# A change to a kernel

A Trainium2 kernel in Tile for eight cores. Each change is traced through the code before it is run; then its result is given, and at the end why.

## The reference

~~~python
import jax, jax.numpy as jnp
from jax import lax
import numpy as np
D_MODEL = 1024
BATCH = 1
SEQ = 256
DEPTH = 2
CHUNK = 64
Q_BLOCK = 128
EPS = 1e-6
N_HEADS = 6
NOPE_DIM = 128
ROPE_DIM = 64
V_DIM = 128
Q_LORA = 384
KV_LORA = 256
ROPE_THETA = 10000.0
ATTN_WIDTH = N_HEADS * V_DIM
POOL_WINDOWS = (2, 4, 8, 16)
N_POOL_GROUPS = len(POOL_WINDOWS)
POOL_GROUP_DIM = 64
POOL_WIDTH = N_POOL_GROUPS * POOL_GROUP_DIM
MIX_WIDTH = ATTN_WIDTH + POOL_WIDTH
IN_COLS = Q_LORA + KV_LORA + ROPE_DIM + POOL_WIDTH
D_FF = 2816
N_EXPERTS = 8
TOP_K = 2
D_FF_EXPERT = 3584
N_DENSE = (DEPTH + 1) // 2
N_MOE = DEPTH // 2
kernel_name = "hybrid_mla_pool_moe_sandwich"
def rms_norm(x, g):
    xf = x.astype(jnp.float32)
    y = xf * lax.rsqrt(jnp.mean(xf * xf, axis=-1, keepdims=True) + EPS)
    return (y * g.astype(jnp.float32)).astype(x.dtype)
def rope_tables(seq):
    inv = 1.0 / (ROPE_THETA ** (jnp.arange(0, ROPE_DIM, 2, dtype=jnp.float32) / ROPE_DIM))
    ang = jnp.arange(seq, dtype=jnp.float32)[:, None] * inv[None, :]
    return jnp.cos(ang), jnp.sin(ang)
def apply_rope(x, cos, sin):
    x1, x2 = jnp.split(x.astype(jnp.float32), 2, axis=-1)
    return jnp.concatenate([x1 * cos - x2 * sin, x2 * cos + x1 * sin], axis=-1).astype(x.dtype)
def chunk_causal_mla(q_nope, q_rope, k_nope, k_rope, v):
    seq = q_nope.shape[1]
    scale = (NOPE_DIM + ROPE_DIM) ** -0.5
    outs = []
    for blk in range(seq // Q_BLOCK):
        q0, q1 = blk * Q_BLOCK, (blk + 1) * Q_BLOCK
        s = (jnp.einsum('bqhd,bkhd->bhqk', q_nope[:, q0:q1], k_nope[:, :q1])
             + jnp.einsum('bqhr,bkr->bhqk', q_rope[:, q0:q1], k_rope[:, :q1])).astype(jnp.float32) * scale
        q_chunk = jnp.arange(q0, q1) // CHUNK
        k_chunk = jnp.arange(q1) // CHUNK
        mask = k_chunk[None, :] <= q_chunk[:, None]
        s = jnp.where(mask[None, None], s, -jnp.inf)
        p = jax.nn.softmax(s, axis=-1).astype(v.dtype)
        outs.append(jnp.einsum('bhqk,bkhd->bqhd', p, v[:, :q1]))
    return jnp.concatenate(outs, axis=1)
def multiscale_pool(u, w, scale):
    b, seq, _ = u.shape
    ug = u.reshape(b, seq, N_POOL_GROUPS, POOL_GROUP_DIM)
    cs = jnp.cumsum(ug.astype(jnp.float32), axis=1)
    cs = jnp.pad(cs, ((0, 0), (1, 0), (0, 0), (0, 0)))
    t = jnp.arange(seq)
    pooled = []
    for g, win in enumerate(POOL_WINDOWS):
        start = jnp.maximum(t + 1 - win, 0)
        sums = cs[:, 1:, g] - jnp.take(cs[:, :, g], start, axis=1)
        cnt = (t + 1 - start).astype(jnp.float32)
        pooled.append(sums / cnt[None, :, None])
    pooled = jnp.stack(pooled, axis=2).astype(u.dtype) - ug
    y = jnp.einsum('bsgc,gcd->bsgd', pooled, w)
    return y.reshape(b, seq, POOL_WIDTH) * scale
def swiglu(h, w_gate, w_up, w_down):
    return (jax.nn.silu(h @ w_gate) * (h @ w_up)) @ w_down
def moe_swiglu(h, w_router, w_gate, w_up, w_down):
    logits = jnp.einsum('bsd,de->bse', h, w_router).astype(jnp.float32)
    top_val, top_idx = lax.top_k(logits, TOP_K)
    gates = jax.nn.softmax(top_val, axis=-1)
    combine = jnp.sum(jax.nn.one_hot(top_idx, N_EXPERTS, dtype=jnp.float32) * gates[..., None],
                      axis=-2).astype(h.dtype)
    out = jnp.zeros_like(h)
    for e in range(N_EXPERTS):
        out = out + combine[..., e:e + 1] * swiglu(h, w_gate[e], w_up[e], w_down[e])
    return out
def setup_float32(seed: int = 0) -> dict:
    key = jax.random.key(0)
    ks = iter(jax.random.split(key, 32))
    f32 = jnp.float32
    def w(shape, fan_in):
        return jax.random.normal(next(ks), shape, f32) * (fan_in ** -0.5)
    def gain(shape):
        return 1.0 + 0.05 * jax.random.normal(next(ks), shape, f32)
    return {
        "x": jax.random.normal(next(ks), (BATCH, SEQ, D_MODEL), f32),
        "attn_pre_g": gain((DEPTH, D_MODEL)),
        "attn_post_g": gain((DEPTH, D_MODEL)),
        "ffn_pre_g": gain((DEPTH, D_MODEL)),
        "ffn_post_g": gain((DEPTH, D_MODEL)),
        "w_in": w((DEPTH, D_MODEL, IN_COLS), D_MODEL),
        "q_norm_g": gain((DEPTH, Q_LORA)),
        "kv_norm_g": gain((DEPTH, KV_LORA)),
        "w_uq": w((DEPTH, Q_LORA, N_HEADS, NOPE_DIM + ROPE_DIM), Q_LORA),
        "w_ukv": w((DEPTH, KV_LORA, N_HEADS, NOPE_DIM + V_DIM), KV_LORA),
        "pool_w": w((DEPTH, N_POOL_GROUPS, POOL_GROUP_DIM, POOL_GROUP_DIM), POOL_GROUP_DIM),
        "pool_scale": gain((DEPTH, POOL_WIDTH)),
        "w_out": w((DEPTH, MIX_WIDTH, D_MODEL), MIX_WIDTH),
        "w_gate_d": w((N_DENSE, D_MODEL, D_FF), D_MODEL),
        "w_up_d": w((N_DENSE, D_MODEL, D_FF), D_MODEL),
        "w_down_d": w((N_DENSE, D_FF, D_MODEL), D_FF),
        "w_router": w((N_MOE, D_MODEL, N_EXPERTS), D_MODEL),
        "w_gate_e": w((N_MOE, N_EXPERTS, D_MODEL, D_FF_EXPERT), D_MODEL),
        "w_up_e": w((N_MOE, N_EXPERTS, D_MODEL, D_FF_EXPERT), D_MODEL),
        "w_down_e": w((N_MOE, N_EXPERTS, D_FF_EXPERT, D_MODEL), D_FF_EXPERT),
    }
def reference_float32(x, attn_pre_g, attn_post_g, ffn_pre_g, ffn_post_g, w_in, q_norm_g, kv_norm_g,
              w_uq, w_ukv, pool_w, pool_scale, w_out, w_gate_d, w_up_d, w_down_d,
              w_router, w_gate_e, w_up_e, w_down_e):
    b, seq, _ = x.shape
    cos, sin = rope_tables(seq)
    splits = [Q_LORA, Q_LORA + KV_LORA, Q_LORA + KV_LORA + ROPE_DIM]
    for l in range(DEPTH):
        h = rms_norm(x, attn_pre_g[l])
        z = h @ w_in[l]
        c_q, c_kv, k_rope, u_pool = jnp.split(z, splits, axis=-1)
        q = jnp.einsum('bsc,chd->bshd', rms_norm(c_q, q_norm_g[l]), w_uq[l])
        q_nope, q_rope = q[..., :NOPE_DIM], q[..., NOPE_DIM:]
        kv = jnp.einsum('bsc,chd->bshd', rms_norm(c_kv, kv_norm_g[l]), w_ukv[l])
        k_nope, v = kv[..., :NOPE_DIM], kv[..., NOPE_DIM:]
        q_rope = apply_rope(q_rope, cos[:, None, :], sin[:, None, :])
        k_rope = apply_rope(k_rope, cos, sin)
        a = chunk_causal_mla(q_nope, q_rope, k_nope, k_rope, v).reshape(b, seq, ATTN_WIDTH)
        p = multiscale_pool(u_pool, pool_w[l], pool_scale[l])
        mix = jnp.concatenate([a, p], axis=-1) @ w_out[l]
        x = x + rms_norm(mix, attn_post_g[l])
        h = rms_norm(x, ffn_pre_g[l])
        if l % 2 == 0:
            i = l // 2
            f = swiglu(h, w_gate_d[i], w_up_d[i], w_down_d[i])
        else:
            i = l // 2
            f = moe_swiglu(h, w_router[i], w_gate_e[i], w_up_e[i], w_down_e[i])
        x = x + rms_norm(f, ffn_post_g[l])
    return x
_drawn_inputs = setup_float32
def setup_float32(seed=0):
    import zlib
    import numpy as np
    out = dict(_drawn_inputs(seed))
    spreads = {}
    factors = {}
    for name, (base, spread) in spreads.items():
        noise = np.random.default_rng([zlib.crc32(name.encode()), seed]).standard_normal(out[name].shape)
        drawn = base * np.exp(spread * noise) if base else spread * noise
        out[name] = __import__('jax').numpy.asarray(drawn.astype(out[name].dtype))
    for name, factor in factors.items():
        out[name] = (out[name] * factor).astype(out[name].dtype)
    return out
def setup_inputs():
    return {k: jnp.asarray(v).astype(jnp.bfloat16) for k, v in setup_float32(0).items()}
def reference(**inputs):
    out = reference_float32(**{k: v.astype(jnp.float32) for k, v in inputs.items()})
    return jax.tree.map(lambda v: v.astype(jnp.bfloat16), out)
~~~

## The kernel

This version passes the check below. Parts that the changes do not touch are left out, as marked.

~~~python
import contextlib
import numpy as np
import concourse.bass as bass
import concourse.tile as tile
from concourse import mybir
BF = mybir.dt.bfloat16
F32 = mybir.dt.float32
F16 = mybir.dt.float16
U32 = mybir.dt.uint32
AF = mybir.ActivationFunctionType
OP = mybir.AluOpType
AX = mybir.AxisListType
# ... lines 13 to 19 stand in the diff
NEG = -1.0e30
def input_shard_spec():
    c8 = ("core_a", "core_b", "hbm")
    return {
        "x": (None, c8, None),
        "w_out": (None, c8, None),
        "w_gate_d": (None, None, c8),
        "w_up_d": (None, None, c8),
        "w_down_d": (None, c8, None),
        "w_gate_e": (None, c8, None, None),
        "w_up_e": (None, c8, None, None),
        "w_down_e": (None, c8, None, None),
    }
def _tables():
# ... lines 34 to 54 left out
    cf = np.zeros((128, 512), np.float32)
    cf[:, 0:128] = qm
    cf[0:64, 128:384] = cosf * SCALE
    cf[64:128, 128:384] = sinf * SCALE
    cf[:, 384:512] = np.arange(128)[None, :]
    pf = np.zeros((8, 128, 76), np.float32)
    pa = np.zeros((8, 128, 768), np.float32)
    t = np.arange(256)
    for c in range(8):
        for h in (0, 64):
            pf[c, h:h + 64, 0:32] = cosf[:, 32 * c:32 * c + 32]
            pf[c, h:h + 64, 32:64] = sinf[:, 32 * c:32 * c + 32]
        pf[c, :, 64] = 1.0 if c < 6 else 0.0
        pf[c, :, 65] = 1.0 if c == 6 else 0.0
        pf[c, :, 66] = 1.0 if c == 7 else 0.0
        pf[c, :, 67 + c] = 1.0
        if c >= 6:
            for half in range(2):
                win = (2, 4, 8, 16)[(c - 6) * 2 + half]
                start = np.maximum(t + 1 - win, 0)
# ... lines 75 to 86 left out
def _body(tc, ins, outs):
# ... lines 88 to 92 left out
    cf_d = nc.inline_tensor(cf_np, name="tab_cf")
    pf_d = nc.inline_tensor(pf_np, name="tab_pf")
    pa_d = nc.inline_tensor(pa_np, name="tab_pa")
    SYNC = mybir.DependencyInfo(mybir.DependencyClass.Sync, mybir.DependencyReason.DATA)
    def after(inst, ev):
        if ev is not None:
            tc.add_manual_dep(inst.ins, ev.ins.name, SYNC, reason="pace")
        return inst
    LNEXP, SILU = "natural_log_exp_and_others", "silu_and_others"
    st = contextlib.ExitStack()
    with st:
        P = st.enter_context(tc.sbuf_pool(name="pers", bufs=1))
# ... lines 105 to 107 left out
        def bank(dt=F32):
            return PS.tile([128, 512 if dt == F32 else 1024], dt, tag="bank", name="bank")
        def ring(pool=None):
            return (pool or GA).tile([128, 12288], BF, tag="ring", name="ring")
        ones = P.tile([128, 128], BF, name="ones")
        nc.vector.memset(ones[:], 1.0)
        epst = P.tile([128, 1], F32, name="epst")
# ... lines 115 to 119 left out
        def warm(n):
            if n > 0:
                sc = bank()
                for _ in range(n):
                    nc.tensor.matmul(sc[:, 0:256], ones[:], fill[:], start=True, stop=True)
        w_in_t = {}
        def load_w_in(l, ev=None):
# ... lines 127 to 132 left out
        def rope_columns(v, ev=None):
            for r in range(2):
                after(nc.gpsimd.tensor_copy(out=v[:, :, 960 + 64 * r:1024 + 64 * r], in_=v[:, :, 640:704]), ev)
                after(nc.gpsimd.tensor_copy(out=v[:, :, 1088 + 64 * r:1120 + 64 * r], in_=v[:, :, 672:704]), ev)
                after(nc.gpsimd.tensor_copy(out=v[:, :, 1120 + 64 * r:1152 + 64 * r], in_=v[:, :, 640:672]), ev)
        xb = P.tile([128, 256], BF, name="xb")
        cb = P.tile([128, 624], BF, name="cb")
        cf = P.tile([128, 512], F32, name="cf")
        qmat = cf[:, 0:128]
        ctab = cf[:, 128:384]
        iota = cf[:, 384:512]
        ident = cb[:, 0:128]
        gnames = ("attn_pre_g", "attn_post_g", "ffn_pre_g", "ffn_post_g")
        grow = P.tile([4, 8, 256], BF, name="grow")
# ... lines 147 to 149 left out
        wsrc = ins["w_in"][0].rearrange("(k p) c -> p k c", p=128)
        nc.sync.dma_start(out=w0[:, :, 384:704], in_=wsrc[:, :, 384:704])
        for q in range(4):
            (nc.scalar if q % 2 == 0 else nc.sync).dma_start(out=xb[q * 32:q * 32 + 32],
                                                             in_=ins["x"][0][:, q * 256:q * 256 + 256])
        nc.scalar.dma_start(out=cf[:, 0:128], in_=cf_d[:, 0:128])
        nc.sync.dma_start(out=cb[:], in_=cb_d[:, :])
        for i, nm in enumerate(gnames):
            nc.gpsimd.dma_start(out=grow[:, 2 * i:2 * i + 2],
                                                           in_=ins[nm].rearrange("l (q j) -> q l j", q=4))
# ... lines 160 to 162 left out
        pid = nc.sync.partition_id()
        head = nc.sync.snap(pid % 6)
        pf = P.tile([128, 76], F32, name="pf")
        nc.sync.dma_start(out=pf[:], in_=pf_d[bass.ds(pid, 1), :, :].rearrange("o p w -> p (o w)"))
        at = {}
        def load_qkv(l, ev=None):
            qg = P.tile([128, 5], BF, name=f"qg{l}")
            after(nc.sync.dma_start(out=qg[:, 0:3], in_=ins["q_norm_g"][l].rearrange("(k p) -> p k", p=128)), ev)
            after(nc.sync.dma_start(out=qg[:, 3:5], in_=ins["kv_norm_g"][l].rearrange("(k p) -> p k", p=128)), ev)
            qgf = P.tile([128, 5], F32, name=f"qgf{l}")
            wuq = P.tile([128, 3, 256], BF, tag="wuq", name=f"wuq{l}")
            after(nc.sync.dma_start(
                out=wuq[:, :, 0:192],
                in_=ins["w_uq"][l].rearrange("(k p) h d -> p k h d", p=128)[:, :, bass.ds(head, 1), :]
                .rearrange("p k o d -> p k (o d)")), ev)
            wkv = P.tile([128, 2, 256], BF, tag="wkv", name=f"wkv{l}")
            after(nc.sync.dma_start(
                out=wkv[:],
                in_=ins["w_ukv"][l].rearrange("(k p) h d -> p k h d", p=128)[:, :, bass.ds(head, 1), :]
                .rearrange("p k o d -> p k (o d)")), ev)
            at["qkv", l] = (wuq, wkv, qgf)
            at["qkv_raw", l] = qg
        def fold_gains(l):
            wuq, wkv, qgf = at["qkv", l]
            fuq = P.tile([128, 3, 256], F16, tag="fuq", name=f"fuq{l}")
            fkv = P.tile([128, 2, 256], F16, tag="fkv", name=f"fkv{l}")
            for k in range(3):
                nc.vector.tensor_scalar(out=fuq[:, k, 0:192], in0=wuq[:, k, 0:192], scalar1=qgf[:, k:k + 1],
                                        scalar2=None, op0=OP.mult)
            for k in range(2):
# ... lines 193 to 222 stand in the diff
            at["rest", l] = wo
# ... lines 224 to 232 stand in the diff
        wdd = dense[:, 5632:8704].rearrange("p (c d) -> p c d", c=3)
        groups = []
        def q_dense(ev):
            after(nc.sync.dma_start(out=wgd, in_=ins["w_gate_d"][0].rearrange("(k p) f -> p k f", p=128)), ev)
            after(nc.sync.dma_start(out=wud, in_=ins["w_up_d"][0].rearrange("(k p) f -> p k f", p=128)), ev)
            after(nc.sync.dma_start(out=wdd[:, 0:2], in_=ins["w_down_d"][0, 0:256].rearrange("(c p) d -> p c d", p=128)), ev)
            after(nc.sync.dma_start(out=wdd[0:96, 2], in_=ins["w_down_d"][0, 256:352]), ev)
        def moe_views(t):
            return (t[:, 0:4096].rearrange("p (k f) -> p k f", k=8),
                    t[:, 4096:8192].rearrange("p (k f) -> p k f", k=8),
                    t[:, 8192:12288].rearrange("p (c d) -> p c d", c=4))
        wgs = ins["w_gate_e"][0, 0].rearrange("(k p) f -> p k f", p=128)
        wus = ins["w_up_e"][0, 0].rearrange("(k p) f -> p k f", p=128)
        wds = ins["w_down_e"][0, 0].rearrange("(c p) d -> p c d", p=128)
        def moe_piece(g, piece, part, ev):
            if piece == 0 and part != 1:
                groups.append(moe_views(ring(GB if g < 4 or g == 6 else GA)))
            a, b, d = groups[g]
            lo, hi = {None: (0, 2), 0: (0, 1), 1: (1, 2)}[part]
            if piece < 8:
# ... lines 253 to 258 left out
                after(nc.sync.dma_start(out=w[:, k, c], in_=src[:, k, g * 512 + c.start:g * 512 + c.stop]), ev)
            else:
                c = slice(512 * lo, 512 * hi)
                after(nc.sync.dma_start(out=d[:, piece - 8, c], in_=wds[:, g * 4 + piece - 8, c]), ev)
        moe_list = [(g, p, None) for g in range(7) for p in range(12)]
        def moe_burst(n, ev):
            while n > 0 and moe_list:
                g, p, part = moe_list.pop(0)
                if part is None and n < 1:
                    moe_list.insert(0, (g, p, 1))
                    part = 0
                n -= 1 if part is None else 0.5
                moe_piece(g, p, part, ev)
        zsend = P.tile([128, 8, 32], F16, name="zsend")
        vp = P.tile([128, 2, 2, 128], F16, name="vp")
        nc.gpsimd.memset(vp[:], 0.0)
        gbt = P.tile([128, 8, 256], BF, name="gbt")
        def gain(i, eng):
            gps = bank()
# ... lines 278 to 282 left out
            else:
                nc.scalar.copy(out=o, in_=gps[:])
        gb = {(nm, l): gbt[:, 2 * i + l] for i, nm in enumerate(gnames) for l in range(2)}
        def coll(dst, src, **kw):
            with tc.collective(replica_groups=G8, shared_outs=[dst], sems=1) as cc:
                (r,) = cc.sems
                inc = cc.remote_dma_broadcast_einops(dst, src, remote_sem=r, **kw)
                cc.wait_inc(r, inc, acquire=[dst])
        def rsqrt_mean(o, tot):
            nc.scalar.activation(out=o, in_=tot, func=AF.Ln, scale=1.0 / 1024, bias=epst[:])
            nc.scalar.activation(out=o, in_=o, func=AF.Exp, scale=-0.5)
        def transposed(h):
            hT = P.tile([128, 2, 4, 32], F16, tag="hT", name="hT")
            pts = [bank(F16) for _ in range(2)]
            for jj in range(2):
                nc.tensor.transpose(pts[jj][:, 0:128], h[:, jj * 128:jj * 128 + 128], idh[:])
            warm(W["tr"])
            nc.scalar.copy(out=hT[:, 0].rearrange("p b c -> p (b c)"), in_=pts[0][:, 0:128])
            ev = nc.vector.tensor_copy(out=hT[:, 1].rearrange("p b c -> p (b c)"), in_=pts[1][:, 0:128])
            return hT, ev
        def jhalf(w, n):
            return w.rearrange("p (q n j) -> p n q j", n=2, q=4)[:, n]
        def summed(recv):
            out_banks = []
            for n in range(2):
                rv = recv[n][:].rearrange("p (b q j) -> p b q j", b=2, q=4)
                pt = bank()
# ... lines 310 to 313 left out
                out_banks.append(pt)
                if n == 0:
                    warm(W["sum"])
            return out_banks
        state = {}
        def residual(recv, gpost, gpre, mid=None):
            pt = summed(recv)
            stat = P.tile([128, 2, 3], F32, tag="stat", name="stat")
            junk = P.tile([128, 256], BF, tag="junk", name="junk")
            junk2 = P.tile([128, 256], F32, tag="junk2", name="junk2")
            u = P.tile([128, 256], F32, tag="u", name="u")
            sp = bank()
            for n in range(2):
                s_ = slice(n * 128, n * 128 + 128)
                nc.vector.tensor_tensor(out=u[:, s_], in0=pt[n][:, 0:128], in1=gpost[:, s_], op=OP.mult)
                nc.scalar.activation(out=junk[:, s_], in_=pt[n][:, 0:128], func=AF.Square, accum_out=stat[:, n, 0:1])
                nc.vector.scalar_tensor_tensor(out=junk2[:, s_], in0=u[:, s_], scalar=2.0, in1=x[:, s_],
                                               op0=OP.mult, op1=OP.mult, accum_out=stat[:, n, 1:2])
                nc.vector.scalar_tensor_tensor(out=junk2[:, s_], in0=u[:, s_], scalar=1.0, in1=u[:, s_],
                                               op0=OP.mult, op1=OP.mult, accum_out=stat[:, n, 2:3])
                warm(W[f"res{n}"])
                nc.tensor.matmul(sp[:, 0:3], qmat, stat[:, n], start=(n == 0), stop=(n == 1))
            if mid is None:
                warm(W["res2"])
            if mid is not None:
                mid[0](u)
                mid[1]()
            r1 = P.tile([128, 1], F32, tag="r1", name="r1")
            ss = P.tile([128, 2], F32, tag="ss", name="ss")
# ... lines 343 to 350 stand in the diff
            nc.vector.scalar_tensor_tensor(out=x[:], in0=u[:], scalar=r1[:], in1=x[:], op0=OP.mult, op1=OP.add)
            h = P.tile([128, 256], F16, tag="h", name="h")
            for n in range(2):
                s_ = slice(n * 128, n * 128 + 128)
                hi = nc.vector.scalar_tensor_tensor(out=h[:, s_], in0=x[:, s_], scalar=r2[:], in1=gpre[:, s_],
                                                    op0=OP.mult, op1=OP.mult)
# ... lines 357 to 369 stand in the diff
                incs = [cc.remote_dma_broadcast_einops(recv[n][:], part[:, n], remote_sem=cc.sems[n],
# ... lines 371 to 424 stand in the diff
            zt = P.tile([128, 4, 8, 32], F16, tag="zt", name="zt")
            zav = zall[:].rearrange("p r (c t) -> p c r t", c=8)
            for ch in range(4):
                nc.vector.tensor_copy(out=zt[:, ch], in_=zav[:, 3 + ch])
            def zb(ch, blk):
                return zt[:, ch - 3, blk * 4:blk * 4 + 4, :].rearrange("p a b -> p (a b)")
            qp = bank()
            for k in range(3):
                nc.tensor.matmul(qp[:, 0:256], fuq[:, k, 0:128], zc(k), start=(k == 0), stop=(k == 2))
            kp = bank()
            for k in range(2):
                nc.tensor.matmul(kp[:, 0:256], fkv[:, k, 0:128], zc(3 + k), start=(k == 0), stop=(k == 1))
            rp = bank()
            for k in range(3):
                nc.tensor.matmul(rp[:, 0:256], fuq[:, k, 128:256], zc(k), start=(k == 0), stop=(k == 2))
            qn = P.tile([128, 256], F16, tag="qn", name="qn")
            nc.scalar.activation(out=qn[:], in_=qp[:, 0:256], func=AF.Copy, scale=SCALE)
            kn = P.tile([128, 256], F16, tag="kn", name="kn")
            nc.scalar.copy(out=kn[:], in_=kp[:, 0:256])
            qr = P.tile([128, 256], F16, tag="qr", name="qr")
            nc.vector.tensor_tensor(out=qr[:], in0=rp[:, 0:256], in1=ctab, op=OP.mult)
            vpp = bank()
            for blk in range(2):
                for k in range(2):
                    nc.tensor.matmul(vpp[:, blk * 128:blk * 128 + 128], zb(3 + k, blk), fkv[:, k, 128:256],
                                     start=(k == 0), stop=(k == 1))
            upp = bank()
            for blk in range(2):
                for k in range(2):
                    nc.tensor.matmul(upp[:, blk * 128:blk * 128 + 128], zb(5 + k, blk), wp[:, k],
                                     start=(k == 0), stop=(k == 1))
            sp2 = {}
            for blk in (1, 0):
                n = 128 if blk == 0 else 256
                sp2[blk] = bank()
                dst = sp2[blk][:, 0:n]
                qs = slice(blk * 128, blk * 128 + 128)
                nc.tensor.matmul(dst, qn[:, qs], kn[:, 0:n], start=True, stop=False)
                nc.tensor.matmul(sp2[blk][:, n - 64:n], cb[0:1, 304:432], cb[0:1, 432:496], start=False, stop=False)
                nc.tensor.matmul(dst, qr[:, qs], zall[:, 0:n // 32, 224:256], start=False, stop=True)
            for h in range(2):
                nc.vector.tensor_copy(
# ... lines 467 to 489 stand in the diff
                    for h in range(2):
                        nc.tensor.matmul(ap[qb][:, 0:128], vp[:, sblk, h, :],
# ... lines 492 to 513 stand in the diff
            if idle is not None:
# ... lines 515 to 520 stand in the diff
        x = P.tile([128, 256], F32, name="x")
        nc.vector.tensor_copy(out=x[:], in_=xb[:])
        idh = P.tile([128, 128], F16, name="idh")
        nc.vector.tensor_copy(out=idh[:], in_=ident)
        warm(W["start"])
        p0 = bank()
        nc.tensor.matmul(p0[:, 0:1], qmat, ss0[:], start=True, stop=True)
        r0 = P.tile([128, 1], F32, tag="r2", name="r0")
        rsqrt_mean(r0[:], p0[:, 0:1])
        tot0 = P.tile([128, 1], F32, tag="tot", name="tot0", bufs=2)
        gain(0, 0)
        warm(W["g0"])
        h = P.tile([128, 256], F16, tag="h", name="h")
        nc.vector.scalar_tensor_tensor(out=h[:], in0=x[:], scalar=r0[:], in1=gb["attn_pre_g", 0], op0=OP.mult, op1=OP.mult)
        hT, _ = transposed(h)
# ... lines 536 to 541 stand in the diff
        def idle0():
            for i in range(1, 4):
                gain(i, 1)
        recv = attention(0, hT, (z0_event, lambda ev: moe_burst(B["a0"], ev)), idle0)
        h, _, _, _ = residual(recv, gb["attn_post_g", 0], gb["ffn_pre_g", 0])
        nc.scalar.preload_act_table_set(SILU)
        hT, ev = transposed(h)
        warm(W["h0"])
        hall = P.tile([128, 8, 256], F16, tag="all", name="hall")
        coll(hall[:], hT[:].rearrange("p a b c -> p (a b c)"), repeat="R p f -> S p R f")
        load_w_in(1, ev)
# ... lines 553 to 555 left out
        moe_burst(B["h0"], ev)
        gT = P.tile([128, 3, 2, 8, 16], BF, tag="gT", name="gT")
        for fc in range(3):
            m = 128 if fc < 2 else 96
            gu = bank()
            for w, o in ((wgd, 0), (wud, 256)):
                for k in range(8):
                    nc.tensor.matmul(gu[0:m, o:o + 256], w[:, k, fc * 128:fc * 128 + m],
                                     hall[:, :, (k % 2) * 128 + (k // 2) * 32:(k % 2) * 128 + (k // 2) * 32 + 32],
                                     start=(k == 0), stop=(k == 7))
            sg = P.tile([128, 512], F32, tag="sg", name="sg")
# ... lines 567 to 581 stand in the diff
        wr = P.tile([128, 8, 8], BF, name="wr")
        after(nc.sync.dma_start(out=wr[:], in_=ins["w_router"][0].rearrange("(k p) e -> p k e", p=128)), e)
        gpk = P.tile([128, 8], BF, name="gpk")
        after(nc.sync.dma_start(out=gpk[:], in_=ins["ffn_pre_g"][1].rearrange("(k p) -> p k", p=128)), e)
        h, _, _, _ = residual(recv, gb["ffn_post_g", 0], gb["attn_pre_g", 1])
        hT, _ = transposed(h)
        wrf = P.tile([128, 8, 8], F32, name="wrf")
        idf = P.tile([128, 128], F32, name="idf")
        lx = P.tile([32, 8], F32, name="lx")
        def logits(t, dst_bank):
            pt = bank()
# ... lines 593 to 597 left out
        def logits_mm(tT, bk):
            for k in range(8):
                nc.tensor.matmul(bk[0:32, 0:8], tT[:, k % 2, k // 2, :], wrf[:, k, :], start=(k == 0), stop=(k == 7))
        def z1_event(ev):
            moe_burst(B["z1"], ev)
            nc.gpsimd.tensor_copy(out=idf[:], in_=ident)
            nc.gpsimd.tensor_tensor(out=wrf[:], in0=wr[:], in1=gpk[:].unsqueeze(2).to_broadcast([128, 8, 8]), op=OP.mult)
        def idle1():
            tT = logits(x, None)
            lb = bank()
            logits_mm(tT, lb)
            nc.vector.tensor_copy(out=lx[:], in_=lb[0:32, 0:8])
        recv = attention(1, hT, (z1_event, lambda ev: moe_burst(B["a1"], ev)), idle1)
# ... lines 611 to 613 left out
        def mid1():
            hold["lb"] = bank()
            logits_mm(hold["tT"], hold["lb"])
        h, hev, r1, r2 = residual(recv, gb["attn_post_g", 1], gb["ffn_pre_g", 1], (mid0, mid1))
        hm = P.tile([128, 4, 2, 256], F16, tag="all", name="hm")
        lg = P.tile([32, 8], F32, name="lg")
        nc.vector.scalar_tensor_tensor(out=lg[:], in0=hold["lb"][0:32, 0:8], scalar=r1[0:32], in1=lx[:], op0=OP.mult, op1=OP.add)
# ... lines 621 to 623 left out
        nc.vector.tensor_tensor(out=gt[:, 0:1], in0=v8[:, 1:2], in1=v8[:, 0:1], op=OP.subtract)
        nc.scalar.activation(out=gt[:, 1:2], in_=gt[:, 0:1], func=AF.Exp, scale=r2[0:32])
# ... lines 626 to 634 left out
        nc.vector.tensor_scalar(out=gt[:, 2:3], in0=gt[:, 1:2], scalar1=1.0, scalar2=None, op0=OP.add)
        gev = nc.vector.tensor_scalar(out=m1[:], in0=iota[0:32, 0:8], scalar1=i8f[:, 1:2], scalar2=gt[:, 1:2], op0=OP.is_equal, op1=OP.mult)
        nc.vector.reciprocal(out=gt[:, 3:4], in_=gt[:, 2:3])
# ... lines 638 to 679 left out
        for half in range(2):
            bk = bank()
# ... lines 682 to 695 left out
        def overflow(ob):
# ... lines 697 to 708 left out
            with tc.For_i(0, 2, 1):
# ... lines 710 to 712 left out
                for half in range(2):
                    bk = bank()
# ... lines 715 to 767 left out
        def gate_up(bk, w, fcs=range(4)):
# ... lines 769 to 777 left out
        def finish_groups():
# ... lines 779 to 781 left out
            for n in range(2):
                yT = P.tile([128, 4, C], BF, tag=f"yT{n}", name=f"yT{n}")
                (nc.vector.tensor_copy if n == 0 else nc.scalar.copy)(
                    out=yT[:].rearrange("p a b -> p (a b)"), in_=yb[n][:, 0:4 * C])
                yt.append(yT)
            return yt
        def turned(yt):
            ys = P.tile([128, 2, 512], BF, tag="zt", name="ys")[0:C]
            for n in range(2):
                tb = bank(BF)
                for q in range(4):
                    nc.tensor.transpose(tb[0:C, q * 128:q * 128 + 128], yt[n][:, q], ident)
                (nc.scalar.copy if n == 0 else nc.vector.tensor_copy)(out=ys[:, n], in_=tb[0:C, 0:512])
            return ys
        prev = None
        for g in range(7):
            wg, wu, wd = groups[g]
            gp = bank()
            gate_up(gp, wg)
            if prev is not None:
                down(g - 1, prev)
            up = [bank(), bank()] if g == 6 else [bank()]
            if g == 6:
                yt = finish_groups()
            gTe = P.tile([128, 4, C], BF, tag="gTe", name="gTe", bufs=2)
            if g < 6:
                gate_up(up[0], wu)
            if g == 0:
                st_ps = bank(F16)
                for b in range(2):
                    nc.tensor.transpose(st_ps[0:C, b * 128:b * 128 + 128], selg[:, b], idh[:])
# ... lines 813 to 822 left out
        for o in (0, 2):
            nc.vector.tensor_tensor(out=gTe[:, o:o + 2].rearrange("p a b -> p (a b)"), in0=sg[:, o * C:(o + 2) * C],
                                    in1=up[o // 2][:, o * C:(o + 2) * C], op=OP.mult)
        ob = []
        for i in range(4):
            bk = bank()
            nc.tensor.matmul(bk[:], selT[:, (i % 2) * 128:(i % 2) * 128 + 128], ys[:, i // 2], start=True, stop=False)
            ob.append(bk)
        ysb = P.tile([C, 2, 4, 128], BF, name="ysb")
        for n in range(2):
            for hf in range(2):
                yd = bank()
                for fc in range(4):
                    nc.tensor.matmul(yd[0:C, 0:256], gTe[:, fc], jhalf(groups[6][2][:, fc], n)[:, 2 * hf:2 * hf + 2],
                                     start=(fc == 0), stop=(fc == 3))
                (nc.scalar.copy if hf == 0 else nc.vector.tensor_copy)(
                    out=ysb[:, n, 2 * hf:2 * hf + 2].rearrange("p a b -> p (a b)"), in_=yd[0:C, 0:256])
# ... lines 840 to 850 stand in the diff
        u = P.tile([128, 256], F32, tag="u", name="uf")
        sp = bank()
        for n in range(2):
            s_ = slice(n * 128, n * 128 + 128)
            nc.scalar.activation(out=junk[:, s_], in_=pt[n][:, 0:128], func=AF.Square, accum_out=ssf[:, n:n + 1])
            nc.vector.tensor_tensor(out=u[:, s_], in0=pt[n][:, 0:128], in1=gb["ffn_post_g", 1][:, s_], op=OP.mult)
            nc.tensor.matmul(sp[:, 0:1], qmat, ssf[:, n:n + 1], start=(n == 0), stop=(n == 1))
        r1 = P.tile([128, 1], F32, tag="r1", name="rf")
        rsqrt_mean(r1[:], sp[:, 0:1])
        xo = P.tile([128, 256], BF, name="xo")
        nc.vector.scalar_tensor_tensor(out=xo[:], in0=u[:], scalar=r1[:], in1=x[:], op0=OP.mult, op1=OP.add)
        xall = P.tile([128, 8, 256], BF, tag="all", name="xall")
# ... lines 863 to 870 left out
~~~

## The check

Each version is built for the chip and then run in the instruction-level simulator with its race detector on. The run must end, and the outputs must be finite and agree with the reference within bounds. A version can fail by a data race, a semaphore race, a deadlock, NaN or inf, wrong values, a read of memory that it has not written, or a refusal by the build. The simulator fills memory that was never written with NaN and refuses most reads of bytes that still belong to an earlier tile. Tile gives a tile its slot at its first write; tiles of one tag take their slots in the order in which the code first writes them, while other ready work may be reordered; a deadlock over slots is found when the kernel is built.

## Change 1, to the kernel above

~~~diff
--- before.py
+++ after.py
@@ -13,7 +13,7 @@
 G8 = [list(range(8))]
 C = 96
 X = 128
-B = dict(z0=0.5, a0=7.5, h0=1.5, f0=11, z1=10, a1=7)
+B = dict(z0=0, a0=7.5, h0=1.5, f0a=0.5, f0=10, z1=10, a1=7)
 W = dict(start=20, g0=9, tr=2, zo=3, z=22, sm=3, av=3, out0=2, out1=4, outf=13, sum=3, res0=4, res1=3, res2=15, h0=18, dn=3, rt=28, ps=4)
 EPS = 1e-6
 SCALE = 192.0 ** -0.5
@@ -193,30 +193,24 @@
                 nc.scalar.activation(out=fkv[:, k], in_=wkv[:, k], func=AF.Copy, scale=qgf[:, 3 + k:4 + k])
             nc.vector.tensor_copy(out=fuq[:, :, 192:224], in_=fuq[:, :, 160:192])
             nc.vector.tensor_copy(out=fuq[:, :, 224:256], in_=fuq[:, :, 128:160])
-            return fuq, fkv
+            pw, psc = at["pool_raw", l]
+            wp = P.tile([128, 2, 128], F16, tag="wp", name=f"wp{l}")
+            for ch in range(2):
+                nc.vector.scalar_tensor_tensor(out=wp[:, ch], in0=pw[:, ch], scalar=pf[:, 65 + ch:66 + ch],
+                                               in1=psc[:, ch * 128:ch * 128 + 128], op0=OP.mult, op1=OP.mult)
+            return fuq, fkv, wp
         def load_pool(l, ev=None):
-            pw = P.tile([128, 2, 128], BF, name=f"pw{l}")
+            pw = P.tile([128, 2, 128], BF, tag="pw", name=f"pw{l}")
             nc.gpsimd.memset(pw[:], 0.0)
             for h in range(2):
                 after(nc.sync.dma_start(out=pw[h * 64:h * 64 + 64, :, h * 64:h * 64 + 64],
                                         in_=ins["pool_w"][l].rearrange("(c h) i d -> h i c d", h=2)[h]), ev)
-            psc = P.tile([128, 2], BF, name=f"psc{l}")
-            after(nc.sync.dma_start(out=psc[:], in_=ins["pool_scale"][l].rearrange("(c p) -> p c", p=128)), ev)
+            psc = P.tile([128, 256], BF, tag="psc", name=f"psc{l}")
+            after(nc.sync.dma_start(out=psc[:], in_=ins["pool_scale"][l].partition_broadcast(128)), ev)
             at["pool_raw", l] = (pw, psc)
         def prepare(l, ev=None):
             rope_columns(w_in_t[l], ev)
             after(nc.gpsimd.tensor_copy(out=at["qkv", l][2][:], in_=at["qkv_raw", l][:]), ev)
-            pw, psc = at["pool_raw", l]
-            wp = P.tile([128, 2, 128], BF, name=f"wp{l}")
-            for ch in range(2):
-                after(nc.gpsimd.tensor_scalar(out=wp[:, ch], in0=pw[:, ch], scalar1=pf[:, 65 + ch:66 + ch],
-                                              scalar2=None, op0=OP.mult), ev)
-            sc = P.tile([128, 1], F32, name=f"sc{l}")
-            pscf = P.tile([128, 2], F32, name=f"pscf{l}")
-            after(nc.gpsimd.tensor_tensor(out=pscf[:], in0=psc[:], in1=pf[:, 65:67], op=OP.mult), ev)
-            nc.gpsimd.tensor_tensor(out=sc[:], in0=pscf[:, 0:1], in1=pscf[:, 1:2], op=OP.add)
-            nc.gpsimd.tensor_tensor(out=sc[:], in0=sc[:], in1=pf[:, 64:65], op=OP.add)
-            at["pool", l] = (wp, sc)
         def load_rest(l, ev=None):
             wo = P.tile([128, 1024], BF, tag="wo", name=f"wo{l}")
             after(nc.sync.dma_start(out=wo[:], in_=ins["w_out"][l]), ev)
@@ -224,9 +218,10 @@
         load_qkv(0)
         load_pool(0)
         prepare(0)
-        nc.sync.dma_start(out=cf[:, 128:512], in_=cf_d[:, 128:512])
         pa = P.tile([128, 768], F16, name="pa")
-        nc.sync.dma_start(out=pa[:], in_=pa_d[bass.ds(pid, 1), :, :].rearrange("o p w -> p (o w)"))
+        def load_tables(ev):
+            after(nc.sync.dma_start(out=cf[:, 128:512], in_=cf_d[:, 128:512]), ev)
+            after(nc.sync.dma_start(out=pa[:], in_=pa_d[bass.ds(pid, 1), :, :].rearrange("o p w -> p (o w)")), ev)
         dense = ring()
         wgd = dense[:, 0:2816].rearrange("p (k f) -> p k f", k=8)
         wud = dense[:, 2816:5632].rearrange("p (k f) -> p k f", k=8)
@@ -343,8 +338,9 @@
             a = P.tile([128, 1], F32, tag="a", name="a")
             r2 = P.tile([128, 1], F32, tag="r2", name="r2")
             tot = P.tile([128, 1], F32, tag="tot", name="tot", bufs=2)
-            rsqrt_mean(r1[:], sp[:, 0:1])
-            nc.vector.tensor_copy(out=ss[:], in_=sp[:, 1:3])
+            nc.scalar.activation(out=r1[:], in_=sp[:, 0:1], func=AF.Ln, scale=1.0 / 1024, bias=epst[:])
+            nc.scalar.copy(out=ss[:], in_=sp[:, 1:3])
+            nc.scalar.activation(out=r1[:], in_=r1[:], func=AF.Exp, scale=-0.5)
             nc.scalar.activation(out=a[:], in_=ss[:, 1:2], func=AF.Identity, scale=r1[:], bias=ss[:, 0:1])
             nc.scalar.activation(out=r2[:], in_=a[:], func=AF.Ln, scale=r1[:], bias=state["tot"][:])
             nc.scalar.activation(out=r2[:], in_=r2[:], func=AF.Exp, scale=-0.5, bias=ln32[:])
@@ -357,13 +353,17 @@
             nc.vector.scalar_tensor_tensor(out=tot[:], in0=a[:], scalar=r1[:], in1=state["tot"][:], op0=OP.mult, op1=OP.add)
             state["tot"] = tot
             return h, hi, r1, r2
-        def send_partials(mms, dt, n_wait=0):
+        def send_partials(mms, dt, parts=2, late=None):
             recv = [P.tile([128, 1024], dt, tag=f"recv{n}", name=f"recv{n}") for n in range(2)]
             part = P.tile([128, 2, 1024], dt, tag="part", name="part")
-            banks = [[mms(b, n) for b in range(2)] for n in range(2)]
-            for n in range(2):
-                nc.vector.tensor_copy(out=part[:, n, 0:512], in_=banks[n][0][:])
-                nc.scalar.copy(out=part[:, n, 512:1024], in_=banks[n][1][:])
+            units = [(n, b, i) for n in range(2) for b in range(2) for i in range(parts)]
+            w = 512 // parts
+            banks = [mms(b, n, i) for n, b, i in units]
+            evs = []
+            for t, (n, b, i) in enumerate(units):
+                o = b * 512 + i * w
+                evs.append((nc.scalar.copy if t % 2 == 0 else nc.vector.tensor_copy)(
+                    out=part[:, n, o:o + w], in_=banks[t][:, 0:w]))
             pace = P.tile([128, 256], BF, tag="junk", name="pace")
             e = nc.scalar.copy(out=pace[:], in_=fill[:])
             with tc.collective(replica_groups=G8, shared_outs=[recv[0][:], recv[1][:]], sems=2) as cc:
@@ -371,54 +371,54 @@
                                                        rearrange="R (S i) c -> S (R i) c") for n in range(2)]
                 for n in range(2):
                     cc.wait_inc(cc.sems[n], incs[n], acquire=[recv[n][:]])
+            if late is not None:
+                late(evs[3 * parts - 1])
             return recv, e
         def perm(t):
             return t.rearrange("p (s b i) -> p b s i", b=2, i=16)
         def attention(l, hT, bursts, idle=None):
             win = w_in_t[l]
-            zp = bank()
-            def zmm(col, c0, m=128):
+            zkv, zq, zr, zu = [bank() for _ in range(4)]
+            def zmm(bk, o, c0):
                 for i, k in enumerate((0, 2, 4, 6, 1, 3, 5, 7)):
-                    nc.tensor.matmul(zp[0:m, col * 32:col * 32 + 32], win[:, k, c0:c0 + m],
+                    nc.tensor.matmul(bk[:, o * 32:o * 32 + 32], win[:, k, c0:c0 + 128],
                                      hT[:, k % 2, k // 2, :], start=(i == 0), stop=(i == 7))
-            zmm(3, 384)
-            zmm(4, 512)
+            zmm(zkv, 0, 384)
+            zmm(zkv, 1, 512)
             for ch in range(3):
-                zmm(ch, ch * 128)
+                zmm(zq, ch, ch * 128)
             sq = P.tile([128, 5, 32], BF, tag="sq", name="sq")
-            nc.scalar.activation(out=sq[:, 3:5].rearrange("p a b -> p (a b)"), in_=zp[:, 96:160], func=AF.Square,
+            nc.scalar.activation(out=sq[:, 3:5].rearrange("p a b -> p (a b)"), in_=zkv[:, 0:64], func=AF.Square,
                                  scale=256 ** -0.5)
-            nc.scalar.activation(out=sq[:, 0:3].rearrange("p a b -> p (a b)"), in_=zp[:, 0:96], func=AF.Square,
+            nc.scalar.activation(out=sq[:, 0:3].rearrange("p a b -> p (a b)"), in_=zq[:, 0:96], func=AF.Square,
                                  scale=384 ** -0.5)
-            zmm(7, 960)
-            zmm(8, 1088)
-            warm(W["zo"])
+            zmm(zr, 0, 960)
+            zmm(zr, 1, 1088)
             sp = bank()
             for ch in (3, 4):
                 nc.tensor.matmul(sp[:, 32:64], ones[:], sq[:, ch], start=(ch == 3), stop=(ch == 4))
             for ch in range(3):
                 nc.tensor.matmul(sp[:, 0:32], ones[:], sq[:, ch], start=(ch == 0), stop=(ch == 2))
-            zmm(5, 704)
-            zmm(6, 832)
+            zmm(zu, 0, 704)
+            zmm(zu, 1, 832)
             rz = P.tile([128, 64], F32, tag="rz", name="rz")
             nc.scalar.activation(out=rz[:], in_=sp[:, 0:64], func=AF.Ln, bias=epst[:])
             nc.scalar.activation(out=rz[:], in_=rz[:], func=AF.Exp, scale=-0.5)
             k1 = P.tile([128, 32], F32, tag="k1", name="k1")
             k2 = P.tile([128, 32], F32, tag="k2", name="k2")
-            nc.vector.tensor_tensor(out=k1[:], in0=zp[:, 224:256], in1=pf[:, 0:32], op=OP.mult)
-            nc.vector.tensor_tensor(out=k2[:], in0=zp[:, 256:288], in1=pf[:, 32:64], op=OP.mult)
+            nc.vector.tensor_tensor(out=k1[:], in0=zr[:, 0:32], in1=pf[:, 0:32], op=OP.mult)
+            nc.vector.tensor_tensor(out=k2[:], in0=zr[:, 32:64], in1=pf[:, 32:64], op=OP.mult)
             nc.vector.tensor_tensor(out=zsend[:, 7, :], in0=k1[:], in1=k2[:], op=OP.add)
-            nc.vector.tensor_tensor(out=zsend[:, 3:5], in0=zp[:, 96:160].rearrange("p (c t) -> p c t", c=2),
+            nc.vector.tensor_copy(out=zsend[:, 5:7].rearrange("p a b -> p (a b)"), in_=zu[:, 0:64])
+            nc.vector.tensor_tensor(out=zsend[:, 3:5], in0=zkv[:, 0:64].rearrange("p (c t) -> p c t", c=2),
                                     in1=rz[:, 32:64].unsqueeze(1).to_broadcast([128, 2, 32]), op=OP.mult)
-            nc.vector.tensor_tensor(out=zsend[:, 0:3], in0=zp[:, 0:96].rearrange("p (c t) -> p c t", c=3),
-                                    in1=rz[:, 0:32].unsqueeze(1).to_broadcast([128, 3, 32]), op=OP.mult)
-            zi = nc.vector.tensor_copy(out=zsend[:, 5:7].rearrange("p a b -> p (a b)"), in_=zp[:, 160:224])
+            zi = nc.vector.tensor_tensor(out=zsend[:, 0:3], in0=zq[:, 0:96].rearrange("p (c t) -> p c t", c=3),
+                                         in1=rz[:, 0:32].unsqueeze(1).to_broadcast([128, 3, 32]), op=OP.mult)
             warm(W["z"])
             zall = P.tile([128, 8, 256], F16, tag="all", name="zall")
             coll(zall[:], zsend[:].rearrange("p a b -> p (a b)"), repeat="R p f -> S p R f")
             bursts[0](zi)
-            fuq, fkv = fold_gains(l)
-            wp, sc = at["pool", l]
+            fuq, fkv, wp = fold_gains(l)
             wo = at["rest", l]
             def zc(ch):
                 return zall[:, :, ch * 32:ch * 32 + 32]
@@ -467,23 +467,17 @@
                     out=vp[:, :, h, h * 64:h * 64 + 64],
                     in_=upp[:, 0:256].rearrange("p (a b) -> p a b", a=2)[:, :, h * 64:h * 64 + 64])
             v = P.tile([128, 2, 128], F16, tag="v", name="v")
-            nc.scalar.copy(out=v[:].rearrange("p a b -> p (a b)"), in_=vpp[:, 0:256])
+            nc.scalar.activation(out=v[:].rearrange("p a b -> p (a b)"), in_=vpp[:, 0:256], func=AF.Copy, scale=pf[:, 64:65])
             mx = P.tile([128, 2], F32, tag="mx", name="mx")
-            sm = P.tile([128, 2], F32, tag="sm", name="sm")
-            ri = P.tile([128, 2], F32, tag="ri", name="ri")
             pe = P.tile([128, 384], F16, tag="pe", name="pe")
             pT = P.tile([128, 384], F16, tag="pT", name="pT")
-            dg = P.tile([128, 2, 128], F16, tag="dg", name="dg")
             for blk in (1, 0):
                 o, n = (0, 128) if blk == 0 else (128, 256)
                 nc.vector.tensor_reduce(out=mx[:, blk:blk + 1], in_=sp2[blk][:, 0:n], axis=AX.X, op=OP.max, negate=True)
                 nc.scalar.activation(out=pe[:, o:o + n], in_=sp2[blk][:, 0:n], func=AF.Exp, bias=mx[:, blk:blk + 1],
-                                     scale=1.0, accum_out=sm[:, blk:blk + 1])
-            for blk in (1, 0):
-                nc.vector.reciprocal(out=ri[:, blk:blk + 1], in_=sm[:, blk:blk + 1])
-                nc.vector.tensor_scalar(out=dg[:, blk], in0=idh[:], scalar1=ri[:, blk:blk + 1],
-                                        scalar2=pf[:, 64:65], op0=OP.mult, op1=OP.mult)
+                                     scale=1.0)
             ap = [bank(), bank()]
+            dn, dn0 = bank(), bank()
             for qb, blocks in ((1, ((0, 1), (1, 2))), (0, ((0, 0),))):
                 first = True
                 for sblk, ai in blocks:
@@ -492,22 +486,30 @@
                                          pa[:, (h * 3 + ai) * 128:(h * 3 + ai + 1) * 128], start=first, stop=False)
                         first = False
             warm(W["sm"])
-            tp = [bank(), bank()]
+            tp = [bank(F16), bank(F16)]
             for i in (1, 2, 0):
-                nc.tensor.matmul(tp[min(i, 1)][:, (i // 2) * 128:(i // 2) * 128 + 128], pe[:, i * 128:i * 128 + 128],
-                                 dg[:, min(i, 1)], start=True, stop=True)
+                nc.tensor.transpose(tp[min(i, 1)][:, (i // 2) * 128:(i // 2) * 128 + 128], pe[:, i * 128:i * 128 + 128],
+                                    idh[:])
             nc.scalar.copy(out=pT[:, 128:384], in_=tp[1][:, 0:256])
-            nc.vector.tensor_copy(out=pT[:, 0:128], in_=tp[0][:, 0:128])
+            nc.scalar.copy(out=pT[:, 0:128], in_=tp[0][:, 0:128])
             aT = P.tile([128, 2, 8, 16], F16, tag="aT", name="aT")
-            nc.tensor.matmul(ap[0][:, 0:128], v[:, 0], pT[:, 0:128], start=False, stop=True)
-            nc.vector.tensor_scalar(out=aT[:, :, 0:4, :], in0=perm(ap[0][:, 0:128]), scalar1=sc[:], scalar2=None, op0=OP.mult)
-            nc.tensor.matmul(ap[1][:, 0:128], v[:, 0], pT[:, 128:256], start=False, stop=False)
-            nc.tensor.matmul(ap[1][:, 0:128], v[:, 1], pT[:, 256:384], start=False, stop=True)
-            nc.scalar.activation(out=aT[:, :, 4:8, :], in_=perm(ap[1][:, 0:128]), func=AF.Copy, scale=sc[:])
+            rb = P.tile([128, 2, 128], F32, tag="junk2", name="rb")
+            for blk in (1, 0):
+                keys = ((0, 128), (1, 256)) if blk else ((0, 0),)
+                dst = dn[:, 0:128] if blk else dn0[:, 0:128]
+                for i, (_, o) in enumerate(keys):
+                    nc.tensor.matmul(dst, om[:], pT[:, o:o + 128], start=(i == 0), stop=False)
+                nc.tensor.matmul(dst, ones[:], pm[:], start=False, stop=True)
+                for i, (sb, o) in enumerate(keys):
+                    nc.tensor.matmul(ap[blk][:, 0:128], v[:, sb], pT[:, o:o + 128], start=False, stop=(i == len(keys) - 1))
+                nc.vector.reciprocal(out=rb[:, blk], in_=dst)
+                nc.vector.tensor_tensor(out=aT[:, :, 4 * blk:4 * blk + 4, :], in0=perm(ap[blk][:, 0:128]),
+                                        in1=perm(rb[:, blk]), op=OP.mult)
             warm(W["av"])
-            def mms(b, n):
+            def mms(b, n, i):
                 bk = bank()
-                nc.tensor.matmul(bk[:], aT[:, b].rearrange("p s i -> p (s i)"), jhalf(wo[:], n), start=True, stop=True)
+                nc.tensor.matmul(bk[:, 0:256], aT[:, b].rearrange("p s i -> p (s i)"),
+                                 jhalf(wo[:], n)[:, 2 * i:2 * i + 2], start=True, stop=True)
                 return bk
             recv, e = send_partials(mms, F16)
             bursts[1](e)
@@ -515,6 +517,10 @@
                 idle()
             warm(W[f"out{l}"])
             return recv
+        om = P.tile([128, 128], F16, name="om")
+        nc.gpsimd.tensor_scalar(out=om[:], in0=ones[:], scalar1=pf[:, 64:65], scalar2=None, op0=OP.mult)
+        pm = P.tile([128, 128], BF, name="pm")
+        nc.gpsimd.tensor_scalar(out=pm[:], in0=ones[:], scalar1=pf[:, 64:65], scalar2=-1.0 / 128, op0=OP.subtract, op1=OP.mult)
         ss0 = P.tile([128, 1], F32, name="ss0")
         junk0 = P.tile([128, 256], BF, tag="junk", name="junk0")
         nc.scalar.activation(out=junk0[:], in_=xb[:], func=AF.Square, accum_out=ss0[:])
@@ -536,6 +542,7 @@
         nc.vector.tensor_scalar(out=tot0[:], in0=p0[:, 0:1], scalar1=1024.0 * EPS, scalar2=None, op0=OP.add)
         state["tot"] = tot0
         def z0_event(ev):
+            load_tables(ev)
             load_rest(0, ev)
             q_dense(ev)
             moe_burst(B["z0"], ev)
@@ -567,15 +574,15 @@
             nc.scalar.activation(out=sg[0:m, 0:256], in_=gu[0:m, 0:256], func=AF.Silu)
             nc.vector.tensor_tensor(out=gT[0:m, fc], in0=perm(sg[0:m, 0:256]), in1=perm(gu[0:m, 256:512]), op=OP.mult)
         nc.scalar.preload_act_table_set(LNEXP)
-        def dmms(b, n):
+        def dmms(b, n, i):
             bk = bank()
             for fc in range(3):
                 m = 128 if fc < 2 else 96
-                nc.tensor.matmul(bk[:], gT[0:m, fc, b].rearrange("p s i -> p (s i)"), jhalf(wdd[0:m, fc], n),
-                                 start=(fc == 0), stop=(fc == 2))
+                nc.tensor.matmul(bk[:, 0:256], gT[0:m, fc, b].rearrange("p s i -> p (s i)"),
+                                 jhalf(wdd[0:m, fc], n)[:, 2 * i:2 * i + 2], start=(fc == 0), stop=(fc == 2))
             return bk
         warm(W["dn"])
-        recv, e = send_partials(dmms, BF)
+        recv, e = send_partials(dmms, BF, late=lambda ev: moe_burst(B["f0a"], ev))
         warm(W["outf"])
         prepare(1, e)
         moe_burst(B["f0"], e)
@@ -840,11 +847,11 @@
         total = nc.values_load(cnti[0:1, 0:1], engines=[EN.PE, EN.DVE, EN.Activation, EN.SP, EN.Pool], min_val=0, max_val=256)
         with tc.If(total > C):
             overflow(ob)
-        def smms(b, n):
+        def smms(b, n, i):
             bk = ob[n * 2 + b]
             nc.tensor.matmul(bk[:], selT[:, b * 128:b * 128 + 128], ysb[:, n].rearrange("p a b -> p (a b)"), start=False, stop=True)
             return bk
-        recv, _ = send_partials(smms, BF)
+        recv, _ = send_partials(smms, BF, 1)
         pt = summed(recv)
         junk = P.tile([128, 256], BF, tag="junk", name="junkf")
         ssf = P.tile([128, 2], F32, tag="ssf", name="ssf")
~~~

### Trace

1. The hunks, in diff order.
 - `B`: `z0` becomes 0, `f0a=0.5` is new, and `f0` goes from 11 to 10.
 - `fold_gains`: builds `wp` on the vector engine from `pw`, `psc` and `pf[:, 65:67]`, and returns it.
 - `load_pool`: tags `pw` and `psc`; `psc` becomes a [128, 256] broadcast.
 - `prepare`: loses `wp`, `sc` and `pscf`.
 - The `cf` tail and `pa` loads move into `load_tables`, called from `z0_event`.
 - `residual`: `ss` is now copied by the scalar engine between Ln and Exp.
 - `send_partials`: `parts` units per (n, b), plus `late`.
 - `attention`: four z banks instead of one, and a new order of `zsend` writes.
 - `v` is scaled by `pf[:, 64:65]`; `sm`, `ri` and `dg` are gone.
 - New banks `dn` and `dn0`, F16 transposes, `rb`, and new constants `om` and `pm`.
 - `mms`, `dmms` and `smms` take `i`.

2. Does the burst arithmetic lose a piece? `a0` takes 7.5, leaving head (0,7,1). `h0=1.5` takes that half and piece 8. `f0a=0.5` takes the first half of piece 9, and `f0=10` brings the total to 19.5. With `z1` and `a1` the total is 36.5, so the head is (3,0,1). `if piece == 0 and part != 1` appended group 3 at its part 0, so its second half finds `groups[3]`. `moe_burst(0, ev)` does nothing, since `while n > 0` fails. The remaining drain is in lines left out.

3. Is `wp` right? `pw` holds the group 2c+h block at rows and columns h*64. Its output column d then means pool channel c*128+h*64+d, and `psc[:, ch * 128:ch * 128 + 128]` gives exactly that channel's scale. `pf[:, 65 + ch]` is 1 on core 6 for ch 0 and on core 7 for ch 1, else 0. So the scale that `sc` used to apply to the output partitions now sits in the columns of `wp`. On attention cores `wp` is 0 and so is the pool part. The values are equal to the old ones and positive in sign.

4. Are the single slots of `pw`, `psc` and `wp` safe across layers? Layer 0's readers are in `fold_gains(0)` and the `upp` matmuls, inside `attention(0)`. `load_w_in(1, ev)` comes after that attention; the `load_pool(1)` call itself is in lines left out. Tile orders a reuse after the earlier readers, and no reader of layer 0 comes later.

5. Do `cf[:, 128:512]` and `pa` have their writers before their first printed readers? `load_tables(ev)` runs in `bursts[0](zi)`, written before `qr` reads `ctab` and before the pool matmuls read `pa`. `iota` is read only in the MoE part. Tile adds the waits.

6. z banks: `zkv` takes columns 0:64, `zq` 0:96, `zr` 0:64 and `zu` 0:64. Each zmm group closes before the next starts in its bank, so a clear of written-bits by `start` cannot break an open sum. The readers use the same columns: `zq[:, 0:96]`, `zkv[:, 0:64]`, `zr[:, 0:32]` and `zr[:, 32:64]`, `zu[:, 0:64]`. All eight chunks of `zsend` are written: 0:3, 3:5, 5:7 and 7. The collective reads `zsend` and gets its dependencies from Tile.

7. PSUM slots after the scores. First writes run `ap[1]`, `ap[0]`, warm, `tp[1]`, `tp[0]`, `dn`, `dn0`, which is seven tiles. The PSUM page gives 8 banks per partition; the pool's `bufs` is in lines left out. Each earlier tile's readers (`mx`, `pe`, `vp`, `v`) depend on none of these seven, so no cycle appears. `send_partials` with parts=2 then writes eight banks before its copies; `ap` and `dn` have been read by then because `mms` needs `aT`, and each copy needs only its own bank. With parts=1 the four `ob` banks are used whole.

8. Transposes: `pe`, `idh` and `bank(F16)` are all 16-bit. i=1 goes to `tp[1]` column 0, i=2 to column 128, i=0 to `tp[0]` column 0. Each row has an even count at unit step, so the PSUM page's pairing rule places every element. `pT[:, 128:384]` takes `tp[1][:, 0:256]`, matching the old offsets.

9. `mms`: `jhalf(wo[:], n)[:, 2 * i:2 * i + 2]` is 2*128 = 256 columns, written to bank columns 0:256 and copied to `part` at o = b*512 + i*256. Units 0, 1 and 7 give (n,o) = (0,0), (0,256) and (1,768). The layout is unchanged. `evs[3 * parts - 1]` is index 5, which exists among eight.

10. The denominator on attention cores, `pf[:, 64]` = 1. `om` = 1, so the matmul with `om[:]` sums `pT` over keys for each query, the same on every partition. `pm` = (1 − 1)·(−1/128) = 0, adding nothing. The reciprocal of that sum times `ap` is softmax-weighted V, as `dg` gave before. `perm(rb[:, blk])` and `perm(ap[blk])` share one [128,2,4,16] shape, with one PSUM input and one SBUF input.

11. The same on cores 6 and 7, where `pf[:, 64]` = 0. `v` is 0, so `ap` holds only the pooled part. `om` is 0, so the key sums are 0 and only `pm` fills `dst`. `pm` is written by `in0=ones[:], scalar1=pf[:, 64:65], scalar2=-1.0 / 128, op0=OP.subtract, op1=OP.mult`. Which way does the subtraction go? The printed `tensor_tensor` with `in0=v8[:, 1:2], in1=v8[:, 0:1], op=OP.subtract` forms second minus first for the gate exponent, so `subtract` there is in0 − in1. Read the same way with the scalar second, `pm` = (1 − 0)·(−1/128) = −1/128.

12. `nc.tensor.matmul(dst, ones[:], pm[:], start=False, stop=True)` sums 128 rows of −1/128, giving `dst` = −1. `reciprocal` gives −1, and `aT` = −1 · `ap`. The former factor was `sc`, the positive pool scale, and step 3 already put that positive scale into `wp`. Could `pa` carry a compensating minus? Its table has no hunk in this diff and was used with the positive `sc`. Nothing later in the diff negates again. A reversed subtraction would give +1, but no flag asks for one; the Trainium skill does not say otherwise.

13. Size of the effect: the pool is 256 of the 1024 mix columns, in both layers, with its sign reversed. `mix` then passes through rms_norm into the residual and the router, so the error is comparable with the signal itself. All numbers stay finite, since `dst` is −1 and not 0.

14. Remaining places. `residual` writes `ss` before `a` reads it. `om` and `pm` are written on GpSimd from `ones` and `pf`, both SBUF, before `attention` is called. `rb` shares tag `junk2` at equal size, with its reads finished before `residual` writes the tag. None of these fails on the printed lines.

15. Weighing: no race, slot cycle or refused operand shows. The sign of `pm` on cores 6 and 7 is met on every schedule and negates the pooled branch. The forecast is finite outputs that disagree with the reference; the residual doubt is the operand order of `subtract` with a scalar.

Verdict before the run: it gives wrong values (chance of passing: 8 in 100).

### Result

The version gave wrong values.

~~~text
AssertionError: relative error 1.380726e+00 > 2e-2
assert 1.3807256609173673 < 0.02
~~~

## Trying a fix

Steps 11 and 12 found it. The relative error 1.380726 against the bound 2e-2 is the negated pool branch: on cores 6 and 7 `pm` is -1/128, so `dst` and its reciprocal are -1. The factor there must be +1, hence `scalar2=1.0 / 128`; attention cores keep 0.

~~~diff
--- before.py
+++ after.py
@@ -521,5 +521,5 @@
         nc.gpsimd.tensor_scalar(out=om[:], in0=ones[:], scalar1=pf[:, 64:65], scalar2=None, op0=OP.mult)
         pm = P.tile([128, 128], BF, name="pm")
-        nc.gpsimd.tensor_scalar(out=pm[:], in0=ones[:], scalar1=pf[:, 64:65], scalar2=-1.0 / 128, op0=OP.subtract, op1=OP.mult)
+        nc.gpsimd.tensor_scalar(out=pm[:], in0=ones[:], scalar1=pf[:, 64:65], scalar2=1.0 / 128, op0=OP.subtract, op1=OP.mult)
         ss0 = P.tile([128, 1], F32, name="ss0")
         junk0 = P.tile([128, 256], BF, tag="junk", name="junk0")
~~~

With 1/128, exact in bf16, 128 rows sum to +1 on cores 6 and 7, so the pooled part keeps the scale already in `wp`. On the other cores `pm` stays 0. One constant changes, with no slot or order touched. The remaining risk is a second numeric fault hidden under the large error, such as in a left-out table; the unit layout, transposes and `wp` columns recount correctly. Chance of passing: 90 in 100.

The patched version passed the check.

The pass confirms steps 11 and 12: with `scalar2=1.0 / 128` alone changed, the outputs agree with the reference; the patched version was not run on a chip. The patch cures the fault. It adds no order and gives up nothing of the change: the divisor from `om` and `pm` and the scale folded into `wp` both stay. The printed lines show no other place with this slip.

## Why change 1 failed

The rule is that `op0=OP.subtract` with a scalar takes `in0` minus the scalar, and `op1` then multiplies the difference. The code's gate exponent suggests that order and the pass bears it out. Before the change `sc` multiplied `ap` by a positive scale and no reciprocal stood on this path, so the sign of a divisor could not reach the pooled columns. The arithmetic has no timing in it, so a chip would be expected to return the same wrong output; not run.

The trace in hindsight. The forecast was right, by the real cause. Steps 11 and 12 decided it, with step 3 showing that the positive scale had already moved into `wp`. The "positive in sign" of step 3 holds of that scale alone: `pool_w` is drawn with both signs, and `wp` keeps them. Recounted: the bursts reach 36.5 pieces, unit 7 starts at column 768, and 256 of 1024 mix columns are negated. Step 11 inferred the scalar form of `subtract` from a `tensor_tensor` line; the patch, which changes only the sign of `scalar2`, settles that doubt. Steps 2, 4 and 7 left the burst drain, the `load_pool(1)` call and the PSUM `bufs` to lines left out; the patched version, which keeps all of these, shows no fault there in this check.

To carry over. When a per-core flag selects between a computed divisor and a constant one, evaluate the subtract-then-multiply constant at both flag values, sign included, and follow it through the sum and the reciprocal on each kind of core.
